# A change to a kernel

A Trainium2 kernel in raw Bass. Each change is traced through the code before it is run; then its result is given, and at the end why.

## The inputs

From the reference program:

~~~python
D_MODEL = 1024
BATCH = 1
SEQ = 512
DEPTH = 2
DEC_BATCH = 1
DEC_SEQ = 256
PAST_LEN = 128
N_META = 16
BLOCK = 128
WINDOW = 128
N_HEADS = 8
N_KV_HEADS = 2
GQA_GROUP = N_HEADS // N_KV_HEADS
HEAD_DIM = 64
Q_DIM = N_HEADS * HEAD_DIM
KV_DIM = N_KV_HEADS * HEAD_DIM
POOL_DIM = D_MODEL // 2
POOL_WINDOWS = (2, 4, 8, 16)
N_POOL_GROUPS = len(POOL_WINDOWS)
POOL_GROUP = POOL_DIM // N_POOL_GROUPS
IN_DIM = Q_DIM + 2 * KV_DIM + POOL_DIM
MIX_DIM = Q_DIM + POOL_DIM
N_FOURIER_GROUPS = 4
FOURIER_GROUP = D_MODEL // N_FOURIER_GROUPS
D_FF = 2816
N_EVEN = (DEPTH + 1) // 2
N_ODD = DEPTH // 2
EPS = 1e-6
NEG_INF = -1e30
kernel_name = "hybrid_bidir_swa_pool_fnet_encoder"
_drawn_inputs = setup_inputs
def setup_inputs(seed: int = 0) -> dict:
    key = jax.random.key(seed)
    ks = jax.random.split(key, 20)
    f32 = jnp.float32
    def nrm(k, shape, scale):
        return jax.random.normal(k, shape, f32) * scale
    def gain(k, shape):
        return 1.0 + 0.02 * jax.random.normal(k, shape, f32)
    return {
        "x_prompt": nrm(ks[0], (BATCH, SEQ, D_MODEL), 1.0),
        "x_sample": nrm(ks[1], (DEC_BATCH, DEC_SEQ, D_MODEL), 1.0),
        "meta_tokens": nrm(ks[2], (N_META, D_MODEL), 1.0),
        "norm_ffn1": gain(ks[3], (DEPTH, D_MODEL)),
        "ffn1_w_gate": nrm(ks[4], (DEPTH, D_MODEL, D_FF), D_MODEL ** -0.5),
        "ffn1_w_up": nrm(ks[5], (DEPTH, D_MODEL, D_FF), D_MODEL ** -0.5),
        "ffn1_w_down": nrm(ks[6], (DEPTH, D_FF, D_MODEL), D_FF ** -0.5),
        "norm_mix": gain(ks[7], (DEPTH, D_MODEL)),
        "w_in_ap": nrm(ks[8], (N_EVEN, D_MODEL, IN_DIM), D_MODEL ** -0.5),
        "attn_sink": nrm(ks[9], (N_EVEN, N_HEADS), 0.5),
        "pool_w": nrm(ks[10], (N_EVEN, N_POOL_GROUPS, POOL_GROUP, POOL_GROUP), POOL_GROUP ** -0.5),
        "pool_scale": gain(ks[11], (N_EVEN, POOL_DIM)),
        "w_out_ap": nrm(ks[12], (N_EVEN, MIX_DIM, D_MODEL), MIX_DIM ** -0.5),
        "w_out_fourier": nrm(ks[13], (N_ODD, D_MODEL, D_MODEL), D_MODEL ** -0.5),
        "norm_ffn2": gain(ks[14], (DEPTH, D_MODEL)),
        "ffn2_w_gate": nrm(ks[15], (DEPTH, D_MODEL, D_FF), D_MODEL ** -0.5),
        "ffn2_w_up": nrm(ks[16], (DEPTH, D_MODEL, D_FF), D_MODEL ** -0.5),
        "ffn2_w_down": nrm(ks[17], (DEPTH, D_FF, D_MODEL), D_FF ** -0.5),
        "norm_final": gain(ks[18], (D_MODEL,)),
    }
def setup_inputs(seed=0):
    import zlib
    import numpy as np
    out = dict(_drawn_inputs(seed))
    spreads = {}
    factors = {'norm_ffn1': 5.222,
     'norm_mix': 3.657,
     'attn_sink': 60.352,
     'pool_scale': 5.024,
     'norm_ffn2': 6.078,
     'norm_final': 8.391}
    for name, (base, spread) in spreads.items():
        noise = np.random.default_rng([zlib.crc32(name.encode()), seed]).standard_normal(out[name].shape)
        drawn = base * np.exp(spread * noise) if base else spread * noise
        out[name] = __import__('jax').numpy.asarray(drawn.astype(out[name].dtype))
    for name, factor in factors.items():
        out[name] = (out[name] * factor).astype(out[name].dtype)
    return out
~~~

## The kernel

This version passes the check below. Parts that the changes do not touch are left out, as marked.

~~~python
from contextlib import ExitStack
import numpy as np
import concourse.bass as bass
from concourse import mybir
from concourse.alu_op_type import AluOpType as ALU
P = 128
D_MODEL, D_FF, N_META = 1024, 2816, 16
L_PROMPT, L_SAMPLE = 512 + N_META, 256 + N_META
SEQS = ((0, L_PROMPT), (L_PROMPT, L_SAMPLE))
T = L_PROMPT + L_SAMPLE
TH = T // 2
KD = D_MODEL // P
FF_TILES = D_FF // P
HALF = FF_TILES // 2
KMAX = HALF
EPS = 1e-6
N_HEADS, HEAD_DIM, WINDOW = 8, 64, 128
POOL_WINDOWS = (2, 4, 8, 16)
NEG_INF = -1e30
PAD = 8
POOL_AT = (PAD, PAD + L_PROMPT + 2 * PAD)
POOL_W = T + 4 * PAD
ATT_TILES = [(s0, L, t, min(P, L - t)) for s0, L in SEQS for t in range(0, L, P)]
KEYS = 3 * P
FT = [(106, [0, 106, 212, 318, L_PROMPT - 106]), (92, [0, 92, L_SAMPLE - 92])]
FT_TILES = [(SEQS[s][0] + t, FT[s][0], s) for s in range(2) for t in FT[s][1]]
FOLD = [L // 2 + 2 for _, L in SEQS]
NF = sum(FOLD)
GROUP = 256
DCOL = GROUP + 2
MX = 66
NORMS = ("ffn1_0", "mix_0", "ffn2_0", "ffn1_1", "mix_1", "ffn2_1", "final")
FFN_BLOCKS = 2 * (2 * HALF + KD)
N_IN = 10
N_TABLE = 4
STAGE, _n = {}, 0
# ... lines 37 to 39 left out
    STAGE[_name] = _n
    _n += _count
N_BLOCKS = _n
FK = 9
def k_tiles(n):
    if n >= N_BLOCKS:
        return 0
    stage = max((s for s in STAGE if STAGE[s] <= n), key=lambda s: STAGE[s])
    at = n - STAGE[stage]
    if stage.startswith("ffn"):
        return KD if at % (2 * HALF + KD) < 2 * HALF else HALF
    return {"w_in": KD, "w_out": KD, "tables": KMAX, "w_fourier": FK}[stage]
def build(nc, x, gains, sinks, ident_in, alibi_in, edges_in, pool_w_in, tables, gate_up, down, w_in,
          w_out, w_fourier, y):
    f32, f32r = mybir.dt.float32, mybir.dt.float32r
    ACT = mybir.ActivationFunctionType
    ctx = ExitStack()
    def sb(name, shape, dt=f32):
        return ctx.enter_context(nc.sbuf_tensor(name, shape, dt))
    def scope(tensors):
        own = ExitStack()
        out = [own.enter_context(nc.sbuf_tensor(name, shape, dt)) for name, shape, dt in tensors]
        own.close()
        return out
    def sem(name):
        return ctx.enter_context(nc.semaphore(name))
    def as32(ap):
        return ap.bitcast(f32)
    h = sb("h", [P, KD, T])
    xn_hi = sb("xn_hi", [P, KD, T], f32r)
    xn_lo = sb("xn_lo", [P, KD, T], f32r)
    raw = [sb(f"raw{s}", [P, KMAX * P]) for s in range(2)]
    w_hi = [sb(f"w_hi{s}", [P, KMAX * P], f32r) for s in range(2)]
    w_lo = [sb(f"w_lo{s}", [P, KMAX * P], f32r) for s in range(2)]
    gain = sb("gain", [P, len(NORMS) * KD + 4])
    sink = sb("sink", [P, N_HEADS])
    ident = sb("ident", [P, P])
    ones = sb("ones", [P, P])
# ... lines 78 to 87 left out
    (q_sb, k_sb, v_sb, v_tok, u_pad, pool_a, pool_b, alibi, edges, pool_w, score, prob_t, out_tok,
     row_max, neg_max, sink_d, row_sum, sink_e, rden) = scope([
        ("q_sb", [P, 4, T], f32), ("k_sb", [P, T], f32), ("v_sb", [P, T], f32),
        ("v_tok", [P, len(ATT_TILES), P], f32), ("u_pad", [P, 4, POOL_W], f32),
        ("pool_a", [P, POOL_W], f32), ("pool_b", [P, POOL_W], f32),
        ("alibi", [P, N_HEADS, KEYS], f32), ("edges", [P, 4, 2, 2, PAD], f32),
        ("pool_w", [P, 4, P], f32), ("score", [P, 8, KEYS], f32), ("prob_t", [P, 2, KEYS], f32),
        ("out_tok", [P, 512], f32),
        ("row_max", [P, 2, 4], f32), ("neg_max", [P, 2, 4], f32), ("sink_d", [P, 2, 4], f32),
        ("row_sum", [P, 2, 8], f32), ("sink_e", [P, 2, 8], f32), ("rden", [P, 2, 8], f32)])
    (y_hi, y_lo, cs_hi, cs_lo, dft_hi, dft_lo, yx_hi, yx_lo, px_hi, px_lo, w_fold, odd) = scope([
        ("y_hi", [P, 2, 8, DCOL], f32r), ("y_lo", [P, 2, 8, DCOL], f32r),
        ("cs_hi", [P, 2 * (5 * FOLD[0] + 3 * FOLD[1])], f32r),
        ("cs_lo", [P, 2 * (5 * FOLD[0] + 3 * FOLD[1])], f32r),
        ("dft_hi", [P, 2, DCOL], f32r), ("dft_lo", [P, 2, DCOL], f32r),
        ("yx_hi", [P, 8, MX], f32r), ("yx_lo", [P, 8, MX], f32r),
        ("px_hi", [P, NF], f32r), ("px_lo", [P, NF], f32r),
        ("w_fold", [P, 8 * P], f32), ("odd", [P, NF], f32)])
    banks = ctx.enter_context(nc.psum_tensor("banks", [P, 8, 512], f32))
    AUX, STAT = 4, 6
    def slot(s, cols=TH):
        return banks[:, 2 * s:2 * s + 2, 0:cols]
    def two(ap):
        return ap.rearrange("p (b t) -> p b t", b=2)
# ... lines 112 to 116 left out
    w_ready = sem("w_ready")
    fold_done = sem("fold_done")
    block_done = sem("block_done")
# ... lines 120 to 138 left out
    def norm_of(stage):
        return NORMS.index(stage)
    LATE_NORMS = (norm_of("ffn2_0"), norm_of("ffn2_1"))
    BCAST_NORMS = [0, 1, 2, 3, 5, 6]
    @block.sync
    def _(sp):
        def load(slot_no, n_half, source, cols, wait=True, first=False):
            if not first:
                sp.wait_ge(w_ready, n_half * 2 + slot_no - 1)
            sp.dma_start(raw[slot_no][:, 0:cols], source).then_inc(raw_full[slot_no], 16)
# ... lines 149 to 166 left out
        def load_stage(stage, source, cols):
            start = STAGE[stage]
            with nc.sync.Fori(0, source.shape[0] // 2) as i:
                for s in range(2):
                    load(s, i + start // 2, source[bass.ds(i * 2 + s, 1)]
                         .rearrange("o p c -> (o p) c"), cols)
# ... lines 173 to 188 left out
    pad_done = sem("pad_done")
# ... lines 190 to 197 left out
    prob_done = sem("prob_done")
    sink_e_done = sem("sink_e_done")
    prob_t_ps = sem("prob_t_ps")
    prob_t_done = sem("prob_t_done")
    head_out = sem("head_out")
    den_done = sem("den_done")
    rden_done = sem("rden_done")
    out_tok_done = sem("out_tok_done")
# ... lines 206 to 214 left out
    pd_ps = sem("pd_ps")
# ... lines 216 to 219 left out
    CD_ORDER = [("cd", 0), ("cd", 1), ("pd", 0), ("cd", 2), ("pd", 1), ("cd", 3), ("pd", 2),
                ("pd", 3), ("px", 4)]
    TABLE_COLS = {1: (0, 4 * FOLD[0]), 2: (4 * FOLD[0], 8 * FOLD[0]),
                  3: (8 * FOLD[0], 10 * FOLD[0] + 6 * FOLD[1])}
    def cs_at(tile, part):
        if tile < 5:
            return (2 * tile + part) * FOLD[0]
        return 10 * FOLD[0] + (2 * (tile - 5) + part) * FOLD[1]
    UNITS = [(i, hd) for i in range(len(ATT_TILES)) for hd in range(N_HEADS)]
    def keys_of(i):
        s0, L, t, rows = ATT_TILES[i]
        return max(0, t - P), min(L, t + 2 * P)
    @block.gpsimd
    def _(pool):
        nc.gpsimd.memset(ones[:, :], 1.0).then_inc(setup_done, 1)
        nc.gpsimd.memset(minus_half[:, :], -0.5).then_inc(setup_done, 1)
        pool.wait_ge(setup_done, 2)
        def power(i):
            pool.wait_ge(var_done, i + 1)
            if i == norm_of("mix_1"):
                for s, (rows, at) in enumerate(FT):
                    c = slice(0, 5) if s == 0 else slice(5, 8)
                    last = nc.gpsimd.tensor_tensor(rstd_tok[0:rows, c], var[0:rows, c],
                                                   minus_half[0:rows, c], ALU.pow)
            else:
                last = nc.gpsimd.tensor_tensor(rstd_tok[0:100, :], var[0:100, :],
                                               minus_half[0:100, :], ALU.pow)
            last.then_inc(rstd_tok_done, 1)
        chain = [0]
        def then(ins):
            chain[0] += 1
            ins.then_inc(pool_chain, 1)
            pool.wait_ge(pool_chain, chain[0])
        power(norm_of("ffn1_0"))
        pool.wait_ge(block_done, STAGE["w_in"])
        nc.gpsimd.memset(u_pad[:, :, :], 0.0).then_inc(pad_done, 1)
        power(norm_of("mix_0"))
        pool.wait_ge(mix_in, 48)
        for g, w in enumerate(POOL_WINDOWS):
            pool.wait_ge(evac_done, STAGE["w_in"] + g + 1)
            u = u_pad[:, g, :]
            lo, hi = 1, POOL_W
            then(nc.gpsimd.tensor_tensor(pool_a[:, lo:hi], u[:, lo - 1:hi - 1], u[:, lo:hi], ALU.add))
# ... lines 263 to 281 left out
            nc.gpsimd.tensor_tensor(u[:, a:b], dst[:, a:b], u[:, a:b], ALU.subtract)\
                .then_inc(pooled_done, 1)
            pool.wait_ge(pooled_done, g + 1)
        power(norm_of("ffn2_0"))
        power(norm_of("ffn1_1"))
        pool.wait_ge(block_done, STAGE["tables"])
        nc.gpsimd.memset(as32(yx_hi[:, :, :]), 0.0).then_inc(yx_zero, 1)
        nc.gpsimd.memset(as32(yx_lo[:, :, :]), 0.0).then_inc(yx_zero, 1)
        power(norm_of("mix_1"))
        pool.wait_ge(yx_zero, 2)
        def fold(n):
            pool.wait_ge(raw_full[n % 2], 16 * (n // 2 + 1))
            pool.wait_ge(w_ready, n)
            a, b = raw[n % 2][:, 0:4 * P], raw[n % 2][:, 4 * P:8 * P]
            nc.gpsimd.tensor_tensor(w_fold[:, 0:4 * P], a, b, ALU.add).then_inc(fold_done, 1)
            nc.gpsimd.tensor_tensor(w_fold[:, 4 * P:8 * P], b, a, ALU.subtract).then_inc(fold_done, 1)
        cd = 0
        for kind, g in CD_ORDER:
            if kind == "cd":
                cd += 1
                pool.wait_ge(cd_done, 8 * cd)
                for (dst, src) in ((yx_hi, y_hi), (yx_lo, y_lo)):
                    for s, (rows, _) in enumerate(FT):
                        c = slice(0, 5) if s == 0 else slice(5, 8)
                        last = nc.gpsimd.tensor_copy(dst[0:rows, c, g:g + 1],
                                                     src[0:rows, g % 2, c, GROUP:GROUP + 1])
                        last.then_inc(yx_done, 1)
        nf = STAGE["w_fourier"]
        for n in (nf, nf + 1):
            fold(n)
        for m in range(KD):
            n = nf + m
            pool.wait_ge(odd_done, m + 1)
            c0 = 0
            for s, (s0, L) in enumerate(SEQS):
# ... lines 317 to 329 left out
    def _(act):
        A = nc.scalar
        def split_hi(s, n, n_half, k, first=False):
            act.wait_ge(raw_full[s], (n_half + 1) * 16)
            if not first:
                act.wait_ge(block_done, n_half * 2 + s - 1)
            A.activation(w_hi[s][:, 0:k * P], raw[s][:, 0:k * P], ACT.Copy).then_inc(w_hi_done, 1)
        def split_hi_static(n):
            if n >= N_BLOCKS:
                return
            s, stage_t, stage_f = n % 2, STAGE["tables"], STAGE["w_fourier"]
            if stage_t <= n < stage_f:
                act.wait_ge(raw_full[s], 16 * (n // 2 + 1))
                act.wait_ge(block_done, stage_t)
                r = n - stage_t
                if r == 0:
                    A.activation(dft_hi[:, :, :], raw[s][:, 0:2 * DCOL].rearrange("p (a b) -> p a b", a=2),
                                 ACT.Copy).then_inc(w_hi_done, 1)
                else:
                    a, b = TABLE_COLS[r]
# ... lines 350 to 352 left out
            elif stage_f <= n < stage_f + KD:
                act.wait_ge(block_done, n - 1)
                act.wait_ge(fold_done, 2 * (n - stage_f) + 2)
                A.activation(w_hi[s][:, 0:8 * P], w_fold[:, :], ACT.Copy)
                A.activation(w_hi[s][:, 8 * P:9 * P], raw[s][:, 8 * P:9 * P], ACT.Copy)\
                    .then_inc(w_hi_done, 1)
            else:
                split_hi(s, n, n // 2, k_tiles(n), first=n < 2)
        def gain_hi(i, m):
            A.activation(xn_hi[:, m, :], h[:, m, :], ACT.Copy,
                         scale=gain[:, i * KD + m:i * KD + m + 1]).then_inc(xn_hi_done, 1)
        def norm_hi(i, m):
            if i < len(NORMS) - 1 and i not in LATE_NORMS:
                gain_hi(i, m)
            act.wait_ge(sum_done, 9 * i + m + 1)
            A.activation(square[:, :], h[:, m, :], ACT.Square).then_inc(sq_done, 1)
# ... lines 369 to 374 left out
                def pair(i, nxt):
                    act.wait_ge(block_done, i * 2 + (b0 + 1))
                    nxt(0)
                    act.wait_ge(evac_done, i * 2 + (b0 + 1))
                    A.activation(gate_t[:, :], gate_t[:, :], ACT.Silu).then_inc(silu_done, 1)
                    act.wait_ge(block_done, i * 2 + (b0 + 2))
                    nxt(1)
                    act.wait_ge(prod_done, i + (jj + 1))
                    A.activation(act_hi[:, bass.ds(i * T, T)], up_t[:, :], ACT.Copy)\
                        .then_inc(act_hi_done, 1)
# ... lines 385 to 412 left out
        for i, (s0, L, t, rows) in enumerate(ATT_TILES):
# ... lines 414 to 416 left out
        def exp_quad(q):
            i = q // 2
            rows = ATT_TILES[i][3]
            k0, k1 = keys_of(i)
            act.wait_ge(neg_done, q + 1)
            if i >= 2:
                act.wait_ge(rden_done, i - 1)
            for c in range(4):
                u = 4 * q + c
                A.activation(score[0:rows, u % 8, 0:k1 - k0], score[0:rows, u % 8, 0:k1 - k0],
                             ACT.Exp, bias=neg_max[0:rows, q % 2, c:c + 1],
                             accum_out=row_sum[0:rows, i % 2, u % 8:u % 8 + 1]).then_inc(prob_done, 1)
            act.wait_ge(sinkd_done, q + 1)
            hb = 4 * (q % 2)
            A.activation(sink_e[0:rows, i % 2, hb:hb + 4], sink_d[0:rows, q % 2, :], ACT.Exp)\
                .then_inc(sink_e_done, 1)
        def prob_copy(u):
            i = u // 8
            rows = ATT_TILES[i][3]
            k0, k1 = keys_of(i)
            act.wait_ge(prob_t_ps, u + 1)
            if u >= 2:
                act.wait_ge(head_out, u - 1)
            for j in range((k1 - k0 + P - 1) // P):
                kr = min(P, k1 - k0 - j * P)
                if kr < P:
                    A.activation(prob_t[0:kr, u % 2, j * P:j * P + rows],
                                 banks[0:kr, 3 + u % 2, j * P:j * P + rows], ACT.Copy)\
                        .then_inc(prob_t_done, 1)
            full = (k1 - k0) // P
            A.activation(prob_t[:, u % 2, 0:full * P].rearrange("p (j r) -> p j r", r=P)[:, :, 0:rows],
                         banks[:, 3 + u % 2, 0:full * P].rearrange("p (j r) -> p j r", r=P)[:, :, 0:rows],
                         ACT.Copy).then_inc(prob_t_done, 1)
        def out_hi(i):
            s0, L, t, rows = ATT_TILES[i]
            act.wait_ge(out_t_ps, i + 1)
            A.activation(xn_hi[:, 0:4, s0 + t:s0 + t + rows],
                         banks[:, 6, :].rearrange("p (k r) -> p k r", k=4)[:, :, 0:rows],
                         ACT.Copy).then_inc(mix_hi_done, 1)
        NQ = len(ATT_TILES) * 2
        for q in range(NQ + 1):
            if q < NQ:
                exp_quad(q)
            if q >= 1:
                for c in range(4):
                    prob_copy(4 * (q - 1) + c)
                if q >= 3 and q % 2 == 1:
                    out_hi((q - 3) // 2)
        out_hi(len(ATT_TILES) - 1)
        for g in range(4):
            act.wait_ge(pool_ps, g + 1)
# ... lines 468 to 471 left out
        for m in range(KD):
            act.wait_ge(block_done, b0 + m + 1)
            split_hi_static(b0 + m + 2)
            act.wait_ge(evac_done, b0 + m + 1)
# ... lines 476 to 484 left out
        cd = pd = 0
        for kind, g in CD_ORDER:
            if kind == "cd":
                for i, (t0, rows, s) in enumerate(FT_TILES):
                    act.wait_ge(cd_ps, cd + 1)
                    if g >= 2 and i == 0:
                        act.wait_ge(yx_done, 4 * (g - 1))
                    A.activation(y_hi[0:rows, g % 2, i, :], banks[0:rows, cd % 4, 0:DCOL], ACT.Copy,
                                 scale=rstd_tok[0:rows, i:i + 1]).then_inc(cd_hi, 1)
                    cd += 1
            elif kind == "pd":
                for part in range(2):
                    act.wait_ge(pd_ps, pd + 1)
                    A.activation(xn_hi[:, 2 * g + part, 0:NF], banks[:, 4 + pd % 4, 0:NF], ACT.Copy)\
                        .then_inc(pd_hi, 1)
# ... lines 500 to 504 left out
        nf = STAGE["w_fourier"]
# ... lines 506 to 519 left out
    def _(dve):
        V = nc.vector
        def split_lo(s, n_half, k):
            dve.wait_ge(w_hi_done, n_half * 2 + (s + 1))
            V.tensor_tensor(w_lo[s][:, 0:k * P], raw[s][:, 0:k * P], as32(w_hi[s][:, 0:k * P]),
                            ALU.subtract).then_inc(w_ready, 1)
        def split_lo_static(n):
# ... lines 527 to 529 left out
            if stage_t <= n < stage_f:
                dve.wait_ge(w_hi_done, n + 1)
                r = n - stage_t
                if r == 0:
                    V.tensor_tensor(dft_lo[:, :, :], raw[s][:, 0:2 * DCOL].rearrange("p (a b) -> p a b", a=2),
                                    as32(dft_hi[:, :, :]), ALU.subtract).then_inc(w_ready, 1)
                else:
                    a, b = TABLE_COLS[r]
                    rows = FT[0][0]
                    V.tensor_tensor(cs_lo[0:rows, a:b], raw[s][0:rows, 0:b - a],
                                    as32(cs_hi[0:rows, a:b]), ALU.subtract).then_inc(w_ready, 1)
            elif stage_f <= n < stage_f + KD:
                dve.wait_ge(w_hi_done, n + 1)
                V.tensor_tensor(w_lo[s][:, 0:8 * P], w_fold[:, :], as32(w_hi[s][:, 0:8 * P]),
                                ALU.subtract)
                V.tensor_tensor(w_lo[s][:, 8 * P:9 * P], raw[s][:, 8 * P:9 * P],
                                as32(w_hi[s][:, 8 * P:9 * P]), ALU.subtract).then_inc(w_ready, 1)
            else:
                split_lo(s, n // 2, k_tiles(n))
        def gain_lo(i, m):
            dve.wait_ge(xn_hi_done, i * KD + m + 1)
            V.scalar_tensor_tensor(xn_lo[:, m, :], h[:, m, :],
                                   gain[:, i * KD + m:i * KD + m + 1], as32(xn_hi[:, m, :]),
                                   ALU.mult, ALU.subtract).then_inc(xn_ready, 1)
        def norm_lo(i, m):
            if i < len(NORMS) - 1 and i not in LATE_NORMS:
                gain_lo(i, m)
            dve.wait_ge(sq_done, i * KD + m + 1)
            dve.wait_ge(sum_done, 9 * i + m + 1)
            V.tensor_tensor(sum_sq[:, :], sum_sq[:, :], square[:, :], ALU.add).then_inc(sum_done, 1)
        def variance(i):
            dve.wait_ge(stat_done, i + 1)
            if i == norm_of("mix_1"):
                for s, (rows, at) in enumerate(FT):
                    c = slice(0, 5) if s == 0 else slice(5, 8)
                    last = V.tensor_scalar(var[0:rows, c], banks[0:rows, STAT, c], 1.0 / D_MODEL,
                                           EPS, ALU.mult, ALU.add)
                    if s == 0:
                        last.then_inc(evac_done, N_TABLE)
            else:
                last = V.tensor_scalar(var[0:100, :], banks[0:100, STAT, 0:KD], 1.0 / D_MODEL, EPS,
                                       ALU.mult, ALU.add)
            last.then_inc(var_done, 1)
            if i < len(NORMS) - 1:
                V.memset(sum_sq[:, :], 0.0).then_inc(sum_done, 1)
        def diagonal(i):
            dve.wait_ge(rstd_tok_done, i + 1)
            V.tensor_tensor(diag[0:100, :].rearrange("p (k t) -> p k t", k=KD),
                            ident[0:100, None, 0:100].to_broadcast([100, KD, 100]),
                            rstd_tok[0:100, :, None].to_broadcast([100, KD, 100]),
                            ALU.mult).then_inc(diag_done, 1)
        def spread(i):
            b = BCAST_NORMS.index(i) + 1
            if i not in LATE_NORMS:
                diagonal(i)
            dve.wait_ge(bcast_done, b)
            V.tensor_copy(two(rstd[:, :]), banks[:, AUX:AUX + 2, 0:TH]).then_inc(rstd_done, 1)
            dve.wait_ge(rstd_done, b)
# ... lines 588 to 639 left out
        b0 = STAGE["w_in"]
        variance(norm_of("mix_0"))
        spread(norm_of("mix_0"))
        dve.wait_ge(pad_done, 1)
        for r in range(N_IN):
            s = r % 2
            dve.wait_ge(block_done, b0 + r + 1)
            if r < 4:
                cut = L_PROMPT - TH
# ... lines 649 to 664 left out
        def score_quad(q):
            i = q // 2
            rows = ATT_TILES[i][3]
            k0, k1 = keys_of(i)
            off = k0 - (ATT_TILES[i][2] - P)
            for c in range(4):
                u = 4 * q + c
                hd = u % 8
                dve.wait_ge(score_ps, u + 1)
                if u >= 8:
                    dve.wait_ge(prob_t_ps, u - 7)
                V.tensor_tensor_reduce(out=score[0:rows, hd, 0:k1 - k0],
                                       in0=banks[0:rows, u % 3, 0:k1 - k0],
                                       in1=alibi[0:rows, hd, off:off + k1 - k0], scale=1.0,
                                       scalar=sink[0:rows, hd:hd + 1], op0=ALU.add, op1=ALU.max,
                                       accum_out=row_max[0:rows, q % 2, c:c + 1])\
                    .then_inc(score_done, 1)
            dve.wait_ge(score_done, 4 * q + 4)
            if q >= 2:
                dve.wait_ge(sink_e_done, q - 1)
            V.tensor_scalar(neg_max[0:rows, q % 2, :], row_max[0:rows, q % 2, :], -1.0, None,
                            ALU.mult).then_inc(neg_done, 1)
            dve.wait_ge(neg_done, q + 1)
            hb = 4 * (q % 2)
            V.tensor_tensor(sink_d[0:rows, q % 2, :], sink[0:rows, hb:hb + 4],
                            neg_max[0:rows, q % 2, :], ALU.add).then_inc(sinkd_done, 1)
        def tile_out(i):
            s0, L, t, rows = ATT_TILES[i]
            dve.wait_ge(prob_done, 8 * i + 8)
            dve.wait_ge(sink_e_done, 2 * i + 2)
            V.tensor_tensor(rden[0:rows, i % 2, :], row_sum[0:rows, i % 2, :],
                            sink_e[0:rows, i % 2, :], ALU.add).then_inc(den_done, 1)
            dve.wait_ge(den_done, i + 1)
            V.reciprocal(rden[0:rows, i % 2, :], rden[0:rows, i % 2, :]).then_inc(rden_done, 1)
            dve.wait_ge(rden_done, i + 1)
            dve.wait_ge(head_out, 8 * i + 8)
            if i:
                dve.wait_ge(out_t_ps, i)
            V.tensor_tensor(out_tok[0:rows, :].rearrange("p (a b) -> p a b", a=8),
                            banks[0:rows, 5, :].rearrange("p (a b) -> p a b", a=8),
                            rden[0:rows, i % 2, :, None].to_broadcast([rows, 8, HEAD_DIM]),
                            ALU.mult).then_inc(out_tok_done, 1)
        def tile_lo(i):
            s0, L, t, rows = ATT_TILES[i]
            dve.wait_ge(mix_hi_done, i + 1)
            V.tensor_tensor(xn_lo[:, 0:4, s0 + t:s0 + t + rows],
                            banks[:, 6, :].rearrange("p (k r) -> p k r", k=4)[:, :, 0:rows],
                            as32(xn_hi[:, 0:4, s0 + t:s0 + t + rows]),
                            ALU.subtract).then_inc(mix_ready, 1)
        NQ = len(ATT_TILES) * 2
        for q in range(NQ):
            score_quad(q)
            if q >= 3 and q % 2 == 1:
                tile_out((q - 3) // 2)
            if q >= 4 and q % 2 == 0:
                tile_lo((q - 4) // 2)
        tile_lo(len(ATT_TILES) - 2)
        tile_out(len(ATT_TILES) - 1)
        tile_lo(len(ATT_TILES) - 1)
        for g in range(4):
            sc = gain[:, len(NORMS) * KD + g:len(NORMS) * KD + g + 1]
            dve.wait_ge(mix_hi_done, len(ATT_TILES) + g + 1)
            V.scalar_tensor_tensor(two(xn_lo[:, 4 + g, :]), slot(g % 2), sc,
                                   two(as32(xn_hi[:, 4 + g, :])), ALU.mult, ALU.subtract)\
# ... lines 729 to 742 left out
        cd = pd = 0
        for kind, g in CD_ORDER:
            if kind == "cd":
                for i, (t0, rows, s) in enumerate(FT_TILES):
                    dve.wait_ge(cd_hi, cd + 1)
                    V.scalar_tensor_tensor(y_lo[0:rows, g % 2, i, :], banks[0:rows, cd % 4, 0:DCOL],
                                           rstd_tok[0:rows, i:i + 1], as32(y_hi[0:rows, g % 2, i, :]),
                                           ALU.mult, ALU.subtract).then_inc(cd_done, 1)
                    cd += 1
            elif kind == "pd":
# ... lines 753 to 762 left out
        nf = STAGE["w_fourier"]
# ... lines 764 to 787 left out
    def _(pe):
        M = nc.tensor
        def triple(out, lhs, rhs, first, last, opening=None):
            (a_hi, a_lo), (b_hi, b_lo) = lhs, rhs
            for j, (a, b) in enumerate(((a_hi, b_hi), (a_hi, b_lo), (a_lo, b_hi))):
                ins = M.matmul(out, a, b, start=first and j == 0, stop=last and j == 2)
                if opening and j == 0:
                    ins.then_inc(*opening)
            return ins
        def token_halves(s, lhs, rhs_hi, rhs_lo, first, last):
            for j, (a, b) in enumerate(((lhs[0], rhs_hi), (lhs[0], rhs_lo), (lhs[1], rhs_hi))):
                for half in range(2):
                    ins = M.matmul(banks[:, 2 * s + half, 0:TH], a, b[:, half * TH:(half + 1) * TH],
                                   start=first and j == 0, stop=last and j == 2)
            return ins
        def open_block(s, n_half):
            pe.wait_ge(w_ready, n_half * 2 + (s + 1))
            if not (isinstance(n_half, int) and n_half == 0):
                pe.wait_ge(evac_done, n_half * 2 + (s - 1))
        def run_block(s, k, rhs, before=None):
            for kt in range(k):
                if before:
                    before(kt)
                lhs = (w_hi[s][:, kt * P:(kt + 1) * P], w_lo[s][:, kt * P:(kt + 1) * P])
                ins = token_halves(s, lhs, *rhs(kt), kt == 0, kt == k - 1)
            ins.then_inc(block_done, 1)
        def xn(kt):
            return xn_hi[:, kt, :], xn_lo[:, kt, :]
        def act_part(kt):
            return act_hi[:, kt * T:(kt + 1) * T], act_lo[:, kt * T:(kt + 1) * T]
        def statistics(i):
            pe.wait_ge(sum_done, 9 * i + 9)
            pe.wait_ge(setup_done, 2)
            tiles = [(100 * k, 100) for k in range(KD)]
            if i == norm_of("mix_1"):
                tiles = [(t0, rows) for t0, rows, _ in FT_TILES]
            for k, (t0, rows) in enumerate(tiles):
                ins = M.matmul(banks[0:rows, STAT, k:k + 1], sum_sq[:, t0:t0 + rows], ones[:, 0:1],
                               start=True, stop=True)
            ins.then_inc(stat_done, 1)
        def broadcast(i):
            pe.wait_ge(diag_done, BCAST_NORMS.index(i) + 1)
            for half in range(2):
                ins = M.matmul(banks[:, AUX + half, 0:TH], ones[0:100, :],
                               diag[0:100, half * TH:(half + 1) * TH], start=True, stop=True)
            ins.then_inc(bcast_done, 1)
# ... lines 834 to 871 left out
        def stage_blocks(stage, lo=0, count=KD, before=None):
            b0 = STAGE[stage]
            with M.Fori(lo // 2, count // 2) as i:
                for s in range(2):
                    open_block(s, i + b0 // 2)
                    run_block(s, KD, xn)
# ... lines 878 to 883 left out
        for i, (s0, L, t, rows) in enumerate(ATT_TILES):
# ... lines 885 to 888 left out
        def scores(u):
            i, hd = UNITS[u]
            s0, L, t, rows = ATT_TILES[i]
            k0, k1 = keys_of(i)
            side = 64 * (hd // 4)
            if u >= 3:
                pe.wait_ge(score_done, u - 2)
            M.matmul(banks[0:rows, u % 3, 0:k1 - k0],
                     q_sb[side:side + 64, hd % 4, s0 + t:s0 + t + rows],
                     k_sb[side:side + 64, s0 + k0:s0 + k1], start=True, stop=True)\
                .then_inc(score_ps, 1)
        def transposes(u):
            i, hd = UNITS[u]
            rows = ATT_TILES[i][3]
            k0, k1 = keys_of(i)
            pe.wait_ge(prob_done, u + 1)
            if u >= 2:
                pe.wait_ge(prob_t_done, TCOUNT[u - 1])
            for j in range((k1 - k0 + P - 1) // P):
                kr = min(P, k1 - k0 - j * P)
                ins = M.transpose(banks[0:kr, 3 + u % 2, j * P:j * P + rows],
                                  score[0:rows, hd, j * P:j * P + kr], ident[0:rows, 0:rows])
            ins.then_inc(prob_t_ps, 1)
        def times_v(u):
            i, hd = UNITS[u]
            s0, L, t, rows = ATT_TILES[i]
            k0, k1 = keys_of(i)
            side = 64 * (hd // 4)
            pe.wait_ge(prob_t_done, TCOUNT[u + 1])
            if u == 0:
                pe.wait_ge(v_tok_done, len(ATT_TILES))
            if hd == 0 and i:
                pe.wait_ge(out_tok_done, i)
            n = (k1 - k0 + P - 1) // P
            tile0 = i - t // P + k0 // P
            for j in range(n):
                kr = min(P, k1 - k0 - j * P)
                ins = M.matmul(banks[0:rows, 5, hd * 64:hd * 64 + 64],
                               prob_t[0:kr, u % 2, j * P:j * P + rows],
                               v_tok[0:kr, tile0 + j, side:side + 64], start=j == 0, stop=j == n - 1)
            ins.then_inc(head_out, 1)
        def out_back(i):
            s0, L, t, rows = ATT_TILES[i]
            pe.wait_ge(out_tok_done, i + 1)
            if i:
                pe.wait_ge(mix_ready, i)
            for k in range(4):
                ins = M.transpose(banks[:, 6, k * P:k * P + rows], out_tok[0:rows, k * P:(k + 1) * P],
                                  ident[0:rows, 0:rows])
            ins.then_inc(out_t_ps, 1)
        TCOUNT = [0]
        for i, hd in UNITS:
            k0, k1 = keys_of(i)
            TCOUNT.append(TCOUNT[-1] + (2 if (k1 - k0) % P else 1))
        NU = len(UNITS)
        AHEAD = 6
        for u in range(NU + AHEAD + 1):
            if u < NU:
                scores(u)
            v = u - AHEAD
            if 0 <= v < NU:
                transposes(v)
            if 1 <= v <= NU:
                times_v(v - 1)
                if v % 8 == 3 and v > 8:
                    out_back(v // 8 - 1)
        out_back(len(ATT_TILES) - 1)
        for g in range(4):
# ... lines 957 to 977 left out
        nt = STAGE["tables"]
        pe.wait_ge(w_ready, nt + 1)
        pe.wait_ge(evac_done, nt)
        cd = pd = 0
        for kind, g in CD_ORDER:
            if kind == "cd":
                for i, (t0, rows, s) in enumerate(FT_TILES):
                    if cd >= 4:
                        pe.wait_ge(cd_done, cd - 3)
                    for kt in range(2):
                        if i == 0:
                            pe.wait_ge(xn_ready, im * KD + 2 * g + kt + 1)
                        x_pair = (xn_hi[:, 2 * g + kt, t0:t0 + rows], xn_lo[:, 2 * g + kt, t0:t0 + rows])
                        ins = triple(banks[0:rows, cd % 4, 0:DCOL], x_pair,
                                     (dft_hi[:, kt, :], dft_lo[:, kt, :]), kt == 0, kt == 1,
                                     (block_done, N_TABLE) if cd == kt == 0 else None)
                    ins.then_inc(cd_ps, 1)
                    cd += 1
                    if cd == 4:
                        statistics(im)
            else:
                parts = range(2) if kind == "pd" else range(1)
                for part in parts:
                    if pd == 0:
                        pe.wait_ge(w_ready, nt + N_TABLE)
                    if pd >= 4:
                        pe.wait_ge(pd_done, pd - 3)
# ... lines 1005 to 1027 left out
        nf = STAGE["w_fourier"]
# ... lines 1029 to 1048 left out
def alibi_table():
    r = np.arange(P)[:, None]
    j = np.arange(KEYS)[None, :] - P
    dist = np.abs(j - r)
    slopes = np.exp2(-8.0 * np.arange(1, N_HEADS + 1) / N_HEADS)
    table = np.where(dist[:, None, :] <= WINDOW, -slopes[None, :, None] * dist[:, None, :], NEG_INF)
    return table.astype(np.float32).reshape(P, N_HEADS * KEYS)
def edge_table():
    out = np.ones((4, 2, 2, PAD))
    for g, w in enumerate(POOL_WINDOWS):
        for s, (_, L) in enumerate(SEQS):
            t = np.arange(L)
            count = np.clip(t + w - w // 2, 0, L) - np.clip(t - w // 2, 0, L)
            out[g, s, 0], out[g, s, 1] = w / count[:PAD], w / count[-PAD:]
    return np.ascontiguousarray(np.broadcast_to(out.astype(np.float32).reshape(1, -1), (P, 4 * 4 * PAD)))
def dft_tables():
# ... lines 1065 to 1073 left out
    for s, (rows, starts) in enumerate(FT):
        L = SEQS[s][1]
# ... lines 1076 to 1092 left out
def kernel(**inputs):
# ... lines 1094 to 1096 left out
    def columns(w, kt):
        lead = w.shape[:-2]
        w = w.reshape(*lead, kt, P, w.shape[-1] // P, P)
        n = len(lead)
        w = w.transpose(*range(n), n + 2, n + 1, n, n + 3)
        return w.reshape(*lead, w.shape[n], P, kt * P)
# ... lines 1103 to 1120 left out
    pool_w = a["pool_w"][0].transpose(1, 0, 2).reshape(P, 4 * P)
# ... lines 1122 to 1125 left out
    w_fourier = columns(np.concatenate([low.reshape(4 * P, -1), high.reshape(4 * P, -1), mid]), FK)
# ... lines 1127 to 1134 left out
    for name, value in arrays.items():
        value = np.ascontiguousarray(value)
        launched[name + "_dram"] = value
        args.append(nc.dram_tensor(name + "_dram", value.shape, mybir.dt.from_np(value.dtype),
                                   kind="ExternalInput").ap())
    args.append(nc.dram_tensor("y_dram", (P, KD * T), mybir.dt.float32, kind="ExternalOutput").ap())
# ... lines 1141 to 1146 left out
~~~

## The check

Each version is built for the chip and then run in the instruction-level simulator with its race detector on. The run must end, and the outputs must be finite and agree with the reference within bounds. A version can fail by a data race, a semaphore race, a deadlock, NaN or inf, wrong values, a read of memory that it has not written, or a refusal by the build. The simulator fills memory that was never written with NaN and refuses most reads of bytes that still belong to an earlier tile.

## Change 1, to the kernel above

~~~diff
--- before.py
+++ after.py
@@ -21,6 +21,7 @@
 POOL_AT = (PAD, PAD + L_PROMPT + 2 * PAD)
 POOL_W = T + 4 * PAD
 ATT_TILES = [(s0, L, t, min(P, L - t)) for s0, L in SEQS for t in range(0, L, P)]
+SCORES = 12
 KEYS = 3 * P
 FT = [(106, [0, 106, 212, 318, L_PROMPT - 106]), (92, [0, 92, L_SAMPLE - 92])]
 FT_TILES = [(SEQS[s][0] + t, FT[s][0], s) for s in range(2) for t in FT[s][1]]
@@ -71,6 +72,8 @@
     raw = [sb(f"raw{s}", [P, KMAX * P]) for s in range(2)]
     w_hi = [sb(f"w_hi{s}", [P, KMAX * P], f32r) for s in range(2)]
     w_lo = [sb(f"w_lo{s}", [P, KMAX * P], f32r) for s in range(2)]
+    dft_hi = sb("dft_hi", [P, 2, DCOL], f32r)
+    dft_lo = sb("dft_lo", [P, 2, DCOL], f32r)
     gain = sb("gain", [P, len(NORMS) * KD + 4])
     sink = sb("sink", [P, N_HEADS])
     ident = sb("ident", [P, P])
@@ -91,18 +94,19 @@
         ("v_tok", [P, len(ATT_TILES), P], f32), ("u_pad", [P, 4, POOL_W], f32),
         ("pool_a", [P, POOL_W], f32), ("pool_b", [P, POOL_W], f32),
         ("alibi", [P, N_HEADS, KEYS], f32), ("edges", [P, 4, 2, 2, PAD], f32),
-        ("pool_w", [P, 4, P], f32), ("score", [P, 8, KEYS], f32), ("prob_t", [P, 2, KEYS], f32),
+        ("pool_w", [P, 4, P], f32), ("score", [P, SCORES, KEYS], f32), ("prob_t", [P, 2, KEYS], f32),
         ("out_tok", [P, 512], f32),
         ("row_max", [P, 2, 4], f32), ("neg_max", [P, 2, 4], f32), ("sink_d", [P, 2, 4], f32),
-        ("row_sum", [P, 2, 8], f32), ("sink_e", [P, 2, 8], f32), ("rden", [P, 2, 8], f32)])
-    (y_hi, y_lo, cs_hi, cs_lo, dft_hi, dft_lo, yx_hi, yx_lo, px_hi, px_lo, w_fold, odd) = scope([
+        ("row_sum", [P, 3, 8], f32), ("sink_e", [P, 3, 8], f32), ("rden", [P, 3, 8], f32)])
+    (y_hi, y_lo, cs_hi, cs_lo, yx_hi, yx_lo, px_hi, px_lo, w_fold0, odd) = scope([
         ("y_hi", [P, 2, 8, DCOL], f32r), ("y_lo", [P, 2, 8, DCOL], f32r),
         ("cs_hi", [P, 2 * (5 * FOLD[0] + 3 * FOLD[1])], f32r),
         ("cs_lo", [P, 2 * (5 * FOLD[0] + 3 * FOLD[1])], f32r),
-        ("dft_hi", [P, 2, DCOL], f32r), ("dft_lo", [P, 2, DCOL], f32r),
         ("yx_hi", [P, 8, MX], f32r), ("yx_lo", [P, 8, MX], f32r),
         ("px_hi", [P, NF], f32r), ("px_lo", [P, NF], f32r),
-        ("w_fold", [P, 8 * P], f32), ("odd", [P, NF], f32)])
+        ("w_fold0", [P, 8 * P], f32), ("odd", [P, NF], f32)])
+    w_fold1, = scope([("w_fold1", [P, 8 * P], f32)])
+    w_fold = (w_fold0, w_fold1)
     banks = ctx.enter_context(nc.psum_tensor("banks", [P, 8, 512], f32))
     AUX, STAT = 4, 6
     def slot(s, cols=TH):
@@ -221,6 +225,9 @@
                 ("pd", 3), ("px", 4)]
     TABLE_COLS = {1: (0, 4 * FOLD[0]), 2: (4 * FOLD[0], 8 * FOLD[0]),
                   3: (8 * FOLD[0], 10 * FOLD[0] + 6 * FOLD[1])}
+    FIRST_CD = (0, 1, 2, 3, 4, 5, 7)
+    def cd_bank(cd):
+        return FIRST_CD[cd] if cd < len(FIRST_CD) else cd % 4
     def cs_at(tile, part):
         if tile < 5:
             return (2 * tile + part) * FOLD[0]
@@ -252,10 +259,12 @@
             pool.wait_ge(pool_chain, chain[0])
         power(norm_of("ffn1_0"))
         pool.wait_ge(block_done, STAGE["w_in"])
-        nc.gpsimd.memset(u_pad[:, :, :], 0.0).then_inc(pad_done, 1)
+        for a, b in ((0, PAD), (PAD + L_PROMPT, POOL_AT[1]), (POOL_AT[1] + L_SAMPLE, POOL_W)):
+            nc.gpsimd.memset(u_pad[:, :, a:b], 0.0).then_inc(pad_done, 1)
         power(norm_of("mix_0"))
         pool.wait_ge(mix_in, 48)
         for g, w in enumerate(POOL_WINDOWS):
+            pool.wait_ge(pad_done, 3)
             pool.wait_ge(evac_done, STAGE["w_in"] + g + 1)
             u = u_pad[:, g, :]
             lo, hi = 1, POOL_W
@@ -289,12 +298,17 @@
         nc.gpsimd.memset(as32(yx_lo[:, :, :]), 0.0).then_inc(yx_zero, 1)
         power(norm_of("mix_1"))
         pool.wait_ge(yx_zero, 2)
+        nf = STAGE["w_fourier"]
         def fold(n):
             pool.wait_ge(raw_full[n % 2], 16 * (n // 2 + 1))
-            pool.wait_ge(w_ready, n)
+            if n == nf + 1:
+                pool.wait_ge(pd_ps, 9)
+            elif n > nf + 1:
+                pool.wait_ge(w_ready, n - 1)
             a, b = raw[n % 2][:, 0:4 * P], raw[n % 2][:, 4 * P:8 * P]
-            nc.gpsimd.tensor_tensor(w_fold[:, 0:4 * P], a, b, ALU.add).then_inc(fold_done, 1)
-            nc.gpsimd.tensor_tensor(w_fold[:, 4 * P:8 * P], b, a, ALU.subtract).then_inc(fold_done, 1)
+            out = w_fold[(n - nf) % 2]
+            nc.gpsimd.tensor_tensor(out[:, 0:4 * P], a, b, ALU.add).then_inc(fold_done, 1)
+            nc.gpsimd.tensor_tensor(out[:, 4 * P:8 * P], b, a, ALU.subtract).then_inc(fold_done, 1)
         cd = 0
         for kind, g in CD_ORDER:
             if kind == "cd":
@@ -306,7 +320,6 @@
                         last = nc.gpsimd.tensor_copy(dst[0:rows, c, g:g + 1],
                                                      src[0:rows, g % 2, c, GROUP:GROUP + 1])
                         last.then_inc(yx_done, 1)
-        nf = STAGE["w_fourier"]
         for n in (nf, nf + 1):
             fold(n)
         for m in range(KD):
@@ -340,8 +353,9 @@
             s, stage_t, stage_f = n % 2, STAGE["tables"], STAGE["w_fourier"]
             if stage_t <= n < stage_f:
                 act.wait_ge(raw_full[s], 16 * (n // 2 + 1))
-                act.wait_ge(block_done, stage_t)
                 r = n - stage_t
+                if r:
+                    act.wait_ge(block_done, stage_t)
                 if r == 0:
                     A.activation(dft_hi[:, :, :], raw[s][:, 0:2 * DCOL].rearrange("p (a b) -> p a b", a=2),
                                  ACT.Copy).then_inc(w_hi_done, 1)
@@ -353,7 +367,7 @@
             elif stage_f <= n < stage_f + KD:
                 act.wait_ge(block_done, n - 1)
                 act.wait_ge(fold_done, 2 * (n - stage_f) + 2)
-                A.activation(w_hi[s][:, 0:8 * P], w_fold[:, :], ACT.Copy)
+                A.activation(w_hi[s][:, 0:8 * P], w_fold[(n - stage_f) % 2][:, :], ACT.Copy)
                 A.activation(w_hi[s][:, 8 * P:9 * P], raw[s][:, 8 * P:9 * P], ACT.Copy)\
                     .then_inc(w_hi_done, 1)
             else:
@@ -419,16 +433,17 @@
             rows = ATT_TILES[i][3]
             k0, k1 = keys_of(i)
             act.wait_ge(neg_done, q + 1)
-            if i >= 2:
-                act.wait_ge(rden_done, i - 1)
+            if i >= 3:
+                act.wait_ge(rden_done, i - 2)
             for c in range(4):
                 u = 4 * q + c
-                A.activation(score[0:rows, u % 8, 0:k1 - k0], score[0:rows, u % 8, 0:k1 - k0],
+                A.activation(score[0:rows, u % SCORES, 0:k1 - k0],
+                             score[0:rows, u % SCORES, 0:k1 - k0],
                              ACT.Exp, bias=neg_max[0:rows, q % 2, c:c + 1],
-                             accum_out=row_sum[0:rows, i % 2, u % 8:u % 8 + 1]).then_inc(prob_done, 1)
+                             accum_out=row_sum[0:rows, i % 3, u % 8:u % 8 + 1]).then_inc(prob_done, 1)
             act.wait_ge(sinkd_done, q + 1)
             hb = 4 * (q % 2)
-            A.activation(sink_e[0:rows, i % 2, hb:hb + 4], sink_d[0:rows, q % 2, :], ACT.Exp)\
+            A.activation(sink_e[0:rows, i % 3, hb:hb + 4], sink_d[0:rows, q % 2, :], ACT.Exp)\
                 .then_inc(sink_e_done, 1)
         def prob_copy(u):
             i = u // 8
@@ -460,8 +475,8 @@
             if q >= 1:
                 for c in range(4):
                     prob_copy(4 * (q - 1) + c)
-                if q >= 3 and q % 2 == 1:
-                    out_hi((q - 3) // 2)
+                if q >= 4 and q % 2 == 0:
+                    out_hi((q - 4) // 2)
         out_hi(len(ATT_TILES) - 1)
         for g in range(4):
             act.wait_ge(pool_ps, g + 1)
@@ -489,7 +504,7 @@
                     act.wait_ge(cd_ps, cd + 1)
                     if g >= 2 and i == 0:
                         act.wait_ge(yx_done, 4 * (g - 1))
-                    A.activation(y_hi[0:rows, g % 2, i, :], banks[0:rows, cd % 4, 0:DCOL], ACT.Copy,
+                    A.activation(y_hi[0:rows, g % 2, i, :], banks[0:rows, cd_bank(cd), 0:DCOL], ACT.Copy,
                                  scale=rstd_tok[0:rows, i:i + 1]).then_inc(cd_hi, 1)
                     cd += 1
             elif kind == "pd":
@@ -540,7 +555,7 @@
                                     as32(cs_hi[0:rows, a:b]), ALU.subtract).then_inc(w_ready, 1)
             elif stage_f <= n < stage_f + KD:
                 dve.wait_ge(w_hi_done, n + 1)
-                V.tensor_tensor(w_lo[s][:, 0:8 * P], w_fold[:, :], as32(w_hi[s][:, 0:8 * P]),
+                V.tensor_tensor(w_lo[s][:, 0:8 * P], w_fold[(n - stage_f) % 2][:, :], as32(w_hi[s][:, 0:8 * P]),
                                 ALU.subtract)
                 V.tensor_tensor(w_lo[s][:, 8 * P:9 * P], raw[s][:, 8 * P:9 * P],
                                 as32(w_hi[s][:, 8 * P:9 * P]), ALU.subtract).then_inc(w_ready, 1)
@@ -640,7 +655,6 @@
         b0 = STAGE["w_in"]
         variance(norm_of("mix_0"))
         spread(norm_of("mix_0"))
-        dve.wait_ge(pad_done, 1)
         for r in range(N_IN):
             s = r % 2
             dve.wait_ge(block_done, b0 + r + 1)
@@ -671,9 +685,9 @@
                 u = 4 * q + c
                 hd = u % 8
                 dve.wait_ge(score_ps, u + 1)
-                if u >= 8:
-                    dve.wait_ge(prob_t_ps, u - 7)
-                V.tensor_tensor_reduce(out=score[0:rows, hd, 0:k1 - k0],
+                if u >= SCORES:
+                    dve.wait_ge(prob_t_ps, u - SCORES + 1)
+                V.tensor_tensor_reduce(out=score[0:rows, u % SCORES, 0:k1 - k0],
                                        in0=banks[0:rows, u % 3, 0:k1 - k0],
                                        in1=alibi[0:rows, hd, off:off + k1 - k0], scale=1.0,
                                        scalar=sink[0:rows, hd:hd + 1], op0=ALU.add, op1=ALU.max,
@@ -692,17 +706,17 @@
             s0, L, t, rows = ATT_TILES[i]
             dve.wait_ge(prob_done, 8 * i + 8)
             dve.wait_ge(sink_e_done, 2 * i + 2)
-            V.tensor_tensor(rden[0:rows, i % 2, :], row_sum[0:rows, i % 2, :],
-                            sink_e[0:rows, i % 2, :], ALU.add).then_inc(den_done, 1)
+            V.tensor_tensor(rden[0:rows, i % 3, :], row_sum[0:rows, i % 3, :],
+                            sink_e[0:rows, i % 3, :], ALU.add).then_inc(den_done, 1)
             dve.wait_ge(den_done, i + 1)
-            V.reciprocal(rden[0:rows, i % 2, :], rden[0:rows, i % 2, :]).then_inc(rden_done, 1)
+            V.reciprocal(rden[0:rows, i % 3, :], rden[0:rows, i % 3, :]).then_inc(rden_done, 1)
             dve.wait_ge(rden_done, i + 1)
             dve.wait_ge(head_out, 8 * i + 8)
             if i:
                 dve.wait_ge(out_t_ps, i)
             V.tensor_tensor(out_tok[0:rows, :].rearrange("p (a b) -> p a b", a=8),
-                            banks[0:rows, 5, :].rearrange("p (a b) -> p a b", a=8),
-                            rden[0:rows, i % 2, :, None].to_broadcast([rows, 8, HEAD_DIM]),
+                            banks[0:rows, 5 + 2 * (i % 2), :].rearrange("p (a b) -> p a b", a=8),
+                            rden[0:rows, i % 3, :, None].to_broadcast([rows, 8, HEAD_DIM]),
                             ALU.mult).then_inc(out_tok_done, 1)
         def tile_lo(i):
             s0, L, t, rows = ATT_TILES[i]
@@ -714,10 +728,11 @@
         NQ = len(ATT_TILES) * 2
         for q in range(NQ):
             score_quad(q)
-            if q >= 3 and q % 2 == 1:
-                tile_out((q - 3) // 2)
             if q >= 4 and q % 2 == 0:
-                tile_lo((q - 4) // 2)
+                tile_out((q - 4) // 2)
+            if q >= 5 and q % 2 == 1:
+                tile_lo((q - 5) // 2)
+        tile_out(len(ATT_TILES) - 2)
         tile_lo(len(ATT_TILES) - 2)
         tile_out(len(ATT_TILES) - 1)
         tile_lo(len(ATT_TILES) - 1)
@@ -745,7 +760,7 @@
             if kind == "cd":
                 for i, (t0, rows, s) in enumerate(FT_TILES):
                     dve.wait_ge(cd_hi, cd + 1)
-                    V.scalar_tensor_tensor(y_lo[0:rows, g % 2, i, :], banks[0:rows, cd % 4, 0:DCOL],
+                    V.scalar_tensor_tensor(y_lo[0:rows, g % 2, i, :], banks[0:rows, cd_bank(cd), 0:DCOL],
                                            rstd_tok[0:rows, i:i + 1], as32(y_hi[0:rows, g % 2, i, :]),
                                            ALU.mult, ALU.subtract).then_inc(cd_done, 1)
                     cd += 1
@@ -907,7 +922,8 @@
             for j in range((k1 - k0 + P - 1) // P):
                 kr = min(P, k1 - k0 - j * P)
                 ins = M.transpose(banks[0:kr, 3 + u % 2, j * P:j * P + rows],
-                                  score[0:rows, hd, j * P:j * P + kr], ident[0:rows, 0:rows])
+                                  score[0:rows, u % SCORES, j * P:j * P + kr],
+                                  ident[0:rows, 0:rows])
             ins.then_inc(prob_t_ps, 1)
         def times_v(u):
             i, hd = UNITS[u]
@@ -917,13 +933,13 @@
             pe.wait_ge(prob_t_done, TCOUNT[u + 1])
             if u == 0:
                 pe.wait_ge(v_tok_done, len(ATT_TILES))
-            if hd == 0 and i:
-                pe.wait_ge(out_tok_done, i)
+            if hd == 0 and i >= 2:
+                pe.wait_ge(out_tok_done, i - 1)
             n = (k1 - k0 + P - 1) // P
             tile0 = i - t // P + k0 // P
             for j in range(n):
                 kr = min(P, k1 - k0 - j * P)
-                ins = M.matmul(banks[0:rows, 5, hd * 64:hd * 64 + 64],
+                ins = M.matmul(banks[0:rows, 5 + 2 * (i % 2), hd * 64:hd * 64 + 64],
                                prob_t[0:kr, u % 2, j * P:j * P + rows],
                                v_tok[0:kr, tile0 + j, side:side + 64], start=j == 0, stop=j == n - 1)
             ins.then_inc(head_out, 1)
@@ -941,7 +957,7 @@
             k0, k1 = keys_of(i)
             TCOUNT.append(TCOUNT[-1] + (2 if (k1 - k0) % P else 1))
         NU = len(UNITS)
-        AHEAD = 6
+        AHEAD = 10
         for u in range(NU + AHEAD + 1):
             if u < NU:
                 scores(u)
@@ -950,7 +966,7 @@
                 transposes(v)
             if 1 <= v <= NU:
                 times_v(v - 1)
-                if v % 8 == 3 and v > 8:
+                if v % 8 == 5 and v > 8:
                     out_back(v // 8 - 1)
         out_back(len(ATT_TILES) - 1)
         for g in range(4):
@@ -982,18 +998,18 @@
         for kind, g in CD_ORDER:
             if kind == "cd":
                 for i, (t0, rows, s) in enumerate(FT_TILES):
-                    if cd >= 4:
+                    if cd >= len(FIRST_CD):
                         pe.wait_ge(cd_done, cd - 3)
                     for kt in range(2):
                         if i == 0:
                             pe.wait_ge(xn_ready, im * KD + 2 * g + kt + 1)
                         x_pair = (xn_hi[:, 2 * g + kt, t0:t0 + rows], xn_lo[:, 2 * g + kt, t0:t0 + rows])
-                        ins = triple(banks[0:rows, cd % 4, 0:DCOL], x_pair,
+                        ins = triple(banks[0:rows, cd_bank(cd), 0:DCOL], x_pair,
                                      (dft_hi[:, kt, :], dft_lo[:, kt, :]), kt == 0, kt == 1,
                                      (block_done, N_TABLE) if cd == kt == 0 else None)
                     ins.then_inc(cd_ps, 1)
                     cd += 1
-                    if cd == 4:
+                    if cd == 3:
                         statistics(im)
             else:
                 parts = range(2) if kind == "pd" else range(1)
~~~

### Trace

1. Hunks in order.
- `SCORES = 12`: new constant.
- `dft_hi`, `dft_lo` become persistent SBUF tensors, 2064 bytes each per partition.
- `score` goes from 8 to 12 slots; `row_sum`, `sink_e`, `rden` from 2 to 3.
- Fourier scope loses dft; `w_fold` becomes `w_fold0` plus `w_fold1` in its own scope.
- `cd_bank`: cd 0..6 in banks 0,1,2,3,4,5,7, later cd%4.
- `u_pad`: three pad memsets, `pad_done` reaching 3; Pool waits for it and DVE's wait goes.
- `fold`: other buffers and waits.
- `split_hi_static`: r==0 drops `block_done`.
- `exp_quad`, `out_hi`, `score_quad`, `tile_out`, `tile_lo`: slots, waits and positions.
- PE: score slots, banks 5/7, AHEAD 10, `out_back` at v%8==5, cd wait from 7, `statistics` at cd==3.

2. Space. Is there room for 12 score slots? h, xn_hi, xn_lo: 76800. Six raw/w tensors of 5632: 33792. dft 4128, gain 240, sink 32, ident and ones 1024. Subtotal 116016. Lines 78-87 are left out; the names used show square, sum_sq, rstd, diag (800 fp32 columns each if no wider) and three small tensors, about 12900. Attention scope: q 12800, k and v 6400, v_tok 4096, u_pad 13312, pool_a/b 6656, alibi 12288, edges 512, pool_w 2048, score 18432, prob_t 3072, out_tok 2048, small ones 384: 82048. The sum is about 210960 bytes. The Trainium skill's SBUF page gives about 208 KiB usable, 212992. It fits with about 2 KB, on an estimate for the left-out declarations.

3. `w_fold1`. `scope` closes its stack at once, so a new scope begins at the same base as `y_hi`. Its 4096 bytes overlay `y_hi` slot 0, tiles 0..3. Can it be written while `y_hi` is live? `fold(nf+1)` has `pool.wait_ge(pd_ps, 9)`: four pd groups of two parts plus one px is 9, so every y matmul is complete (the tensor-engine page has matmuls complete in program order). DVE's read of `y_hi` was covered by Pool's `cd_done` 32. Pool's own yx copies read `y_hi` too, and px, the ninth, needs them done (`yx_done`). Closed by the 9.

4. Fold reuse. For n = nf+2, buffer 0 was read by block nf; `w_ready, n - 1` = nf+1 means blocks 0..nf are split, ACT's copy included through `w_hi_done`. The same holds to nf+7. fold(nf) waits only for `raw_full`, but `w_fold0` comes after `cd_done` 32, when attention and FFN are over. Each reader uses `(n - stage_f) % 2`, matching `(n - nf) % 2`.
Deadlock question: does px need fold(nf+1)? px needs `yx_done` copies, which Pool performs before folding. ACT's visible pd loop ends before `nf` is set; partly left-out lines place the splits. Nothing printed puts a split of nf+1 before px.

5. dft. With r==0 no longer waiting for `block_done`, ACT writes `dft_hi` during ffn1_1. The tensor is now outside every scope, so no alias exists, and `raw_full` orders the raw read. `dft_lo` follows `w_hi_done`; PE follows `w_ready, nt + 1`. The other r keep the wait.

6. u_pad. Columns: pads 0:8, 536:552, 824:832; interiors 8:536 and 552:824, with POOL_AT[1] = 552. All 832 are covered if the interior is written by the evacuation (649-664 left out). DVE no longer waits for the memset, but the two touch disjoint columns. DVE's `block_done, b0 + r + 1` keeps it after FFN use of those bytes. Pool waits `pad_done, 3` before reading.

7. cd banks. cd=7 goes to bank 3, last used by cd 3; wait `cd_done` 4 covers it. cd=8: bank 0, wait 5. cd=11: bank 3, last cd 7, wait 8. cd=31: bank 3, last cd 27, wait 28. Banks 4, 5 (AUX) were last read by `spread`, earlier on DVE than the evacuations in `evac_done, nt`. Bank 7 was last used in attention. pd=0 writes bank 4 after cd 15, which waited for 12, beyond cd 4; bank 7 (cd 6) likewise.
Does PE stall before statistics? ACT's cd evacuation needs `rstd_tok`, hence `statistics`, issued after cd 2; the first `cd_done` wait is at cd 7. Bank 6 is skipped by FIRST_CD, so the variance read is alone there. No cycle.

8. Score ring. DVE unit 12 writes slot 0 after `prob_t_ps` 1, the transpose of unit 0; unit 63 after 52, which is unit 51. ACT's exp preceded each transpose through `prob_done`. ACT, DVE and PE all use `u % SCORES`; alibi and sink still use hd.

9. Three-slot sums. exp for tile 3 writes slot 0 after `rden_done` 1, when tile 0's sum and reciprocal have finished; tile 7 needs 5. `sink_e` is behind the same wait. The DVE product reading `rden` three tiles back precedes the next `den` write in the stream by several ops with waits.

10. Banks 5/7. Tile 2 rewrites bank 5 after `out_tok_done` 1 (tile 0); tile 7 rewrites bank 7 after 6 (tile 5). Tile 1's first use of bank 7 follows unit 0's `v_tok_done` wait. Each head's group closes before the next head's start, so clearing the bank's bits loses nothing (PSUM page). ACT does not read banks 5 or 7; DVE reads tile i there while PE writes the other bank.

11. Deadlock, middle trip. DVE at q=8 runs `tile_out(2)` having scored through unit 35. It needs `head_out` 24: times_v(23) at v=24, u=34; scores(34) needs score_done 32, present. transposes(24) needs exp quad 6, present. prob_copy(23) is in ACT trip 6, where exp_quad(6) needs rden_done 1, given by tile_out(0) at q=4. `out_t_ps` 2 is out_back(1) at v=21; it needs out_tok_done 2 (q=6) and mix_ready 1 (tile_lo(0) at q=5). All earlier.
`tile_lo(2)` at q=9 needs out_hi(2) in ACT trip 8, after prob_copy(31): transposes(31), u=41, scores(41) needs score_done 39; DVE has 40. On the way out_back(2) at v=29 needs tile_out(2), done at q=8.

12. First trips. tile_out(0) at q=4 needs times_v(7), v=8, u=18: score_done 16, present (20). DVE unit 19 needs `prob_t_ps` 8, transposes(7) at u=17, present by that order.

13. Tail. DVE does tile_out 0..5 (q=4..14), tile_lo 0..5 (q=5..15), then 6 and 7. ACT does out_hi 0..6 at q=4..16, then 7. PE does out_back 0..6 at v=13..61, then 7. out_back(6) at v=61 needs tile_out(6): head_out 56 from v=56 and out_t_ps 6 from v=53. tile_lo(5) needs prob_copy(55) and out_back(5), both before v=61. out_hi(6) follows prob_copy(63), transposed at v=63, after out_back(6). Counts agree and no cycle forms.

14. Weighing. No fault found. The riskiest new access is `w_fold1` over `y_hi`, closed by `pool.wait_ge(pd_ps, 9)`. Residual doubt lies in the SBUF total, about 2 KB under the limit with declarations left out, and in the unseen split placement. The forecast is a pass.

Verdict before the run: it passes the check (chance of passing: 86 in 100).

### Result

The version passed the check.

## Why change 1 passed

A near version deadlocked:

~~~text
DeadlockException: Deadlock detected!
simulate(): machine quiescent with 17 timeline(s) still parked — deadlock:
  Core 0: DVE waits for ACT, ACT waits for PE, PE waits for DVE.
  The program has branches, so an instruction said to be still to come may never run.
  Core 0: DVE is stuck at I-2851 (TensorTensor, kernel.py:724): mix_hi_done (Sem152) is 0 and must be >= 1. ACT I-1272 (Activation, kernel.py:46
~~~

From that version to this one (the hunks that bear on the fault; 6 others are left out):

~~~diff
--- before.py
+++ after.py
@@ -476,6 +476,6 @@
                 for c in range(4):
                     prob_copy(4 * (q - 1) + c)
-                if q >= 3 and q % 2 == 1:
-                    out_hi((q - 3) // 2)
+                if q >= 4 and q % 2 == 0:
+                    out_hi((q - 4) // 2)
         out_hi(len(ATT_TILES) - 1)
         for g in range(4):
@@ -729,8 +729,9 @@
         for q in range(NQ):
             score_quad(q)
-            if q >= 3 and q % 2 == 1:
-                tile_out((q - 3) // 2)
             if q >= 4 and q % 2 == 0:
-                tile_lo((q - 4) // 2)
+                tile_out((q - 4) // 2)
+            if q >= 5 and q % 2 == 1:
+                tile_lo((q - 5) // 2)
+        tile_out(len(ATT_TILES) - 2)
         tile_lo(len(ATT_TILES) - 2)
         tile_out(len(ATT_TILES) - 1)
~~~

The place most easily broken was the distance between the score lookahead and the out projection. `AHEAD = 10` puts `out_back(0)` at v = 13, u = 23, behind `scores(23)`, whose `pe.wait_ge(score_done, u - 2)` asks for 21.

In the near version DVE runs `tile_lo(0)` at q = 4, when only 20 units are scored. It waits on `mix_hi_done`, raised by `out_hi(0)`, which waits on `out_t_ps` from `out_back(0)`. That is the message's DVE, ACT, PE, DVE: `mix_hi_done` "is 0 and must be >= 1". The PE instruction is not in the cut message; `scores(23)` is likely.

Here `if q >= 5 and q % 2 == 1:` with `tile_lo((q - 5) // 2)` scores 24 units first, so 21 is met.

Moving `out_hi` matters too. Before `out_back(0)`, PE runs `times_v(12)`, which needs `prob_copy(12)` in ACT trip 4. The near version's `out_hi(0)` stands in trip 3, a second cycle (not run alone). `if q >= 4 and q % 2 == 0:` puts it after that copy.

The rule comes from the code: each engine's waits must be met by work that precedes the waiter. The message gives the cycle.

On a chip. No chip run of this version is shown, and a pass in the simulator leaves that open.

The trace in hindsight. The forecast was right. Steps 11 to 13 decided it: `tile_lo(2)` at q = 9 needs 39 scores and has 40, and the tail counts recount correctly. The tightest wait by margin there is that one; the near version's own stop, `tile_lo(0)`, was not run by hand in step 12, though step 11 gives its place, q = 5.

Step 10 is false as worded: "ACT does not read banks 5 or 7". ACT's `y_hi` copies read `cd_bank(cd)`, which is 5 and 7 at cd 5 and 6.

Step 2 rested on an estimate for left-out declarations, steps 4 and 6 on unseen lines. The pass settles that the build finds space and that no hang arises from the unseen split placement.

To carry over. When a lookahead grows in a kernel with hand-ordered engine streams, find the loop trip at which each consumer blocks and count whether the producers it needs lie behind waits that only its own later trips can meet. Do this for the first trip as well as a middle one.
